# A change to a kernel

A Trainium2 kernel in raw Bass. Each change is traced through the code before it is run; then its result is given, and at the end why.

## The inputs

From the reference program:

~~~python
D_MODEL = 1024
BATCH = 1
SEQ = 1024
DEPTH = 2
N_MIXERS = 3
ROPE_THETA = 500000.0
EPS = 1e-6
BLOCK = 128
A_HEADS = 16
A_KV_HEADS = 4
A_HEAD_DIM = D_MODEL // A_HEADS
A_ROT_DIM = A_HEAD_DIM // 4
A_WINDOW = 128
B_CONV_WIDTH = 3
C_HEADS = 16
C_NOPE_DIM = 64
C_ROPE_DIM = 32
C_V_DIM = 64
C_Q_RANK = 384
C_KV_RANK = 256
D_FF = ((8 * D_MODEL + 767) // 768) * 256
N_LAYERS_A = (DEPTH + N_MIXERS - 1) // N_MIXERS
N_LAYERS_B = (DEPTH + N_MIXERS - 2) // N_MIXERS
N_LAYERS_C = DEPTH // N_MIXERS
kernel_name = 'hybrid_swa_sink_shortconv_mla_swiglu'
_drawn_inputs = setup_inputs
def setup_inputs(seed: int = 0) -> dict:
    key = jax.random.key(seed)
    ks = jax.random.split(key, 24)
    d = D_MODEL
    out_scale = (2 * DEPTH) ** -0.5
    qkv_width = (A_HEADS + 2 * A_KV_HEADS) * A_HEAD_DIM
    dqk = C_NOPE_DIM + C_ROPE_DIM
    return {
        'x': _normal(ks[0], (BATCH, SEQ, d), 1.0),
        'positions': jax.random.randint(ks[1], (BATCH, 1), 0, 4096, dtype=jnp.int32) + jnp.arange(SEQ, dtype=jnp.int32)[None, :],
        'mix_norm': 1.0 + _normal(ks[2], (DEPTH, d), 0.02),
        'ffn_norm': 1.0 + _normal(ks[3], (DEPTH, d), 0.02),
        'a_w_qkv': _normal(ks[4], (N_LAYERS_A, d, qkv_width), d ** -0.5),
        'a_q_norm': 1.0 + _normal(ks[5], (N_LAYERS_A, A_HEAD_DIM), 0.02),
        'a_k_norm': 1.0 + _normal(ks[6], (N_LAYERS_A, A_HEAD_DIM), 0.02),
        'a_sinks': _normal(ks[7], (N_LAYERS_A, A_HEADS), 0.5),
        'a_w_o': _normal(ks[8], (N_LAYERS_A, A_HEADS * A_HEAD_DIM, d), (A_HEADS * A_HEAD_DIM) ** -0.5 * out_scale),
        'b_w_in': _normal(ks[9], (N_LAYERS_B, d, 3 * d), d ** -0.5),
        'b_conv_w': _normal(ks[10], (N_LAYERS_B, B_CONV_WIDTH, d), B_CONV_WIDTH ** -0.5),
        'b_w_out': _normal(ks[11], (N_LAYERS_B, d, d), d ** -0.5 * out_scale),
        'c_w_down': _normal(ks[12], (N_LAYERS_C, d, C_Q_RANK + C_KV_RANK + C_ROPE_DIM), d ** -0.5),
        'c_q_a_norm': 1.0 + _normal(ks[13], (N_LAYERS_C, C_Q_RANK), 0.02),
        'c_kv_a_norm': 1.0 + _normal(ks[14], (N_LAYERS_C, C_KV_RANK), 0.02),
        'c_w_q_up': _normal(ks[15], (N_LAYERS_C, C_Q_RANK, C_HEADS * dqk), C_Q_RANK ** -0.5),
        'c_w_kv_up': _normal(ks[16], (N_LAYERS_C, C_KV_RANK, C_HEADS * (C_NOPE_DIM + C_V_DIM)), C_KV_RANK ** -0.5),
        'c_q_norm': 1.0 + _normal(ks[17], (N_LAYERS_C, dqk), 0.02),
        'c_k_norm': 1.0 + _normal(ks[18], (N_LAYERS_C, dqk), 0.02),
        'c_w_o': _normal(ks[19], (N_LAYERS_C, C_HEADS * C_V_DIM, d), (C_HEADS * C_V_DIM) ** -0.5 * out_scale),
        'f_w_gate_up': _normal(ks[20], (DEPTH, d, 2 * D_FF), d ** -0.5),
        'f_w_down': _normal(ks[21], (DEPTH, D_FF, d), D_FF ** -0.5 * out_scale),
    }
def setup_inputs(seed=0):
    import zlib
    import numpy as np
    out = dict(_drawn_inputs(seed))
    spreads = {}
    factors = {'mix_norm': 3.528, 'ffn_norm': 4.784, 'a_q_norm': 8.0, 'a_k_norm': 8.0, 'a_sinks': 29.915}
    for name, (base, spread) in spreads.items():
        noise = np.random.default_rng([zlib.crc32(name.encode()), seed]).standard_normal(out[name].shape)
        drawn = base * np.exp(spread * noise) if base else spread * noise
        out[name] = jnp.asarray(drawn.astype(out[name].dtype))
    for name, factor in factors.items():
        out[name] = (out[name] * factor).astype(out[name].dtype)
    return out
~~~

## The kernel

This version passes the check below. Parts that the changes do not touch are left out, as marked.

~~~python
import concourse.bass as bass
import numpy as np
from concourse import mybir
F32 = mybir.dt.float32
F32R = mybir.dt.float32r
I32 = mybir.dt.int32
ALU = mybir.AluOpType
ACT = mybir.ActivationFunctionType
AX_X = mybir.AxisListType.X
P = 128
D = 1024
S = 1024
KT = D // P
NBLK = S // P
HALF = 512
# ... lines 16 to 18 left out
HQ, HKV, HD = 16, 4, 64
GRP = HQ // HKV
NQK = HQ + HKV
QKW = NQK * HD
QKVW = (HQ + 2 * HKV) * HD
# ... lines 24 to 26 left out
PIECE = 1024
NEG = -1e30
AHEAD = 3
Q_PIECES = QKVW * D // P // PIECE
# ... lines 31 to 35 left out
class Phase:
# ... lines 37 to 39 left out
        self.after = [v + (n // stages if s < stages else 0) for s, v in enumerate(landed)]
    def piece(self, c, j):
        return c * self.per + (self.base + j)
# ... lines 43 to 48 left out
PH_Q = Phase(0, Q_PIECES, 4, 4, 4, [0, 0, 0, 0])
# ... lines 50 to 76 left out
def pt_count(n, last):
    done = min(n, HKV) + 2 * max(n - HKV, 0)
    return done + (1 if n < HKV or not last else 2)
HEAD_GROUP = (0, 1, 2, None, 3)
HEAD_COLUMNS = (0, 0, 1, 2, 1)
HEADS_USED = (1, 2, 3, 5, 6)
ROUNDS = 6
ROUND_HEADS = (0, 1, 2, 3, 3, 4)
ROUND_TILE = (0, 1, 2, 4, 5, 3)
ROUND_ACT = (1, 4)
def round_count(b, i):
    mine = [r for r in range(ROUNDS) if (r in ROUND_ACT) == (i in ROUND_ACT)]
    return len(mine) * b + mine.index(i) + 1
def rounds_beside(s):
    b, g = s // HKV, s % HKV
    if s >= NBLK * HKV or (g and b + 1 == NBLK):
        return None, None
    return (((b, 5), None), ((b + 1, 0), (b + 1, 1)), ((b + 1, 2), None), ((b + 1, 3), (b + 1, 4)))[g]
def heads_beside(s):
    b, g = s // HKV + 1, s % HKV
# ... lines 97 to 102 stand in the diff
def decoder_kernel(nc, ctx, t, out):
    KB = 1024
    base = (nc.sbuf_base + 127) // 128 * 128
    def sb(name, shape, dt, kb):
        return nc.alloc_sbuf_tensor_at(name, [P] + shape, dt, offset=int(base + kb * KB))
    X = sb("X", [KT, S], F32, 0)
    H = sb("H", [2, KT, S], F32R, 32)
    STG = sb("STG", [4, PIECE], F32, 96)
    WR = sb("WR", [6, 2, PIECE], F32R, 112)
    A = sb("A", [2, 2, S], F32R, 160)
    SG = sb("SG", [2, HALF], F32, 176)
    A32 = sb("A32", [2, HALF], F32, 180)
    BG = sb("BG", [S], F32, 144)
    CG = sb("CG", [S], F32, 148)
    ZC = sb("ZC", [CW - 1 + S], F32, 152)
    YC = sb("YC", [HALF], F32, 157)
    XN = sb("XN", [NBLK, D], F32, 144)
    QKV = sb("QKV", [NBLK, QKVW], F32, 144)
# ... lines 121 to 128 stand in the diff
    RS = sb("RS", [2, HALF], F32, 200)
    NS = sb("NS", [12], F32, 204)
    IDN = sb("IDN", [P], F32, 206)
    ONE = sb("ONE", [P], F32, 206.5)
    GT = sb("GT", [G_ROWS], F32, 207)
    ASQ = sb("ASQ", [2, HALF], F32, 192)
    COS = sb("COS", [NBLK, ROT], F32, 196)
    SIN = sb("SIN", [NBLK, ROT], F32, 196.5)
    MASK = sb("MASK", [3 * P], F32, 197)
    GBC = sb("GBC", [2 * HD + HQ], F32, 198.5)
    RT = sb("RT", [HALF // HD, ROT], F32, 199.125)
    RU = sb("RU", [HALF // HD, ROT], F32, 199.625)
    SSQ = sb("SSQ", [3, NBLK, HALF // HD], F32, 200.125)
# ... lines 142 to 148 stand in the diff
    ROWS = sb("ROWS", [2 * HD + HQ], F32, 203.5)
    POSI = sb("POSI", [P], I32, 204.125)
    POSF = sb("POSF", [P], F32, 204.625)
    GRAW = sb("GRAW", [P], F32, 205.125)
    OUTB = sb("OUTB", [NBLK, D], F32, 32)
    PS = nc.alloc_psum_tensor("PS", [P, 8, HALF], F32)
    def sem(name):
        return ctx.enter_context(nc.semaphore(name))
    s_x = [sem(f"s_x{b}") for b in range(NBLK)]
    s_row, s_pos, s_gain = sem("s_row"), sem("s_pos"), sem("s_gain")
    s_idn0, s_idn, s_one = sem("s_idn0"), sem("s_idn"), sem("s_one")
    s_gt_sb, s_half = sem("s_gt_sb"), sem("s_half")
    stg = [sem(f"stg{s}") for s in range(4)]
    w_hi, w_split, w_used = sem("w_hi"), sem("w_split"), sem("w_used")
    x_tr, x_act, x_dve = sem("x_tr"), sem("x_act"), sem("x_dve")
    n_sq, n_acc, n_ss, n_v, n_r, n_dg, n_bc, n_rs, n_hi, n_lo = (
        sem("n_" + s) for s in "sq acc ss v r dg bc rs hi lo".split())
    t_sq, t_v, t_r = (sem("tok_" + s) for s in "sq v r".split())
    q_done, q_act, q_dve = sem("q_done"), sem("q_act"), sem("q_dve")
# ... lines 168 to 175 stand in the diff
        sem(s) for s in "b_done c_done bc_copied bc_scaled z_halo z_done y_done".split())
    d_done, add_done = sem("d_done"), sem("add_done")
    t_done, t_act, t_dve, s_out = sem("t_done"), sem("t_act"), sem("t_dve"), sem("s_out")
    c_mask0, c_mask, y_step = (sem(s) for s in "c_mask0 c_mask y_step".split())
    def round_target(b, i):
        r = ROUND_TILE[i]
        return QT[:, 4 * r:4 * r + 4, :] if r < 4 else KTT[:, r - 4, :, b % 2, :]
    def angle(i):
        return ANG[:, 0, i, :].rearrange("p (b f) -> p b f", b=NBLK)
    def half(h):
        return slice(h * HALF, (h + 1) * HALF)
    def blk(b):
        return slice(b * P, (b + 1) * P)
# ... lines 189 to 192 left out
    def sync_program(sp):
        def load(ph, c, j, src, cols=None):
            p = ph.piece(c, j)
            if not isinstance(p, int) or p >= AHEAD:
                sp.wait_ge(w_split, p + (1 - AHEAD))
            dst = STG[:, ph.stage(j), :]
            if cols:
                dst = dst.rearrange("p (k n) -> p k n", n=cols)
            sp.dma_start(dst, src).then_inc(stg[ph.stage(j)], 16)
        def columns(w, at, n):
            return w[:, bass.ds(at, n)].rearrange("(k p) n -> p k n", p=P)
        def load_q(c, j):
            rows = w_qkv[j * 2 * P:(j + 1) * 2 * P, c * HALF:(c + 1) * HALF]
            load(PH_Q, c, j, rows.rearrange("(k p) n -> p k n", p=P), HALF)
# ... lines 207 to 210 left out
        sp.dma_start(ROWS[0:1, 0:HD], t["a_q_norm"]).then_inc(s_row, 16)
        sp.dma_start(ROWS[0:1, HD:2 * HD], t["a_k_norm"]).then_inc(s_row, 16)
        sp.dma_start(ROWS[0:1, 2 * HD:2 * HD + HQ], t["a_sinks"]).then_inc(s_row, 16)
        for b in range(NBLK):
            sp.dma_start(XN[:, b, :], x_dram[blk(b), :]).then_inc(s_x[b], 16)
# ... lines 216 to 218 left out
        for n in range(AHEAD, Q_PIECES):
            load_q(n // 4, n % 4)
        sp.wait_ge(r_done, 6 * NBLK)
        for n in range(O_PIECES):
            if n == AHEAD:
                sp.wait_ge(a_sc, NBLK * HKV)
# ... lines 225 to 240 left out
        for b in range(NBLK):
            sp.wait_ge(t_act, b + 1)
            sp.wait_ge(t_dve, b + 1)
            sp.dma_start(out_dram[blk(b), :], OUTB[:, b, :]).then_inc(s_out, 16)
        sp.wait_ge(s_out, 16 * NBLK)
    def split_hi(act, ph, c, j):
# ... lines 247 to 251 left out
        nc.scalar.activation(WR[:, ph.slot(j), 0, :], STG[:, ph.stage(j), :], ACT.Copy).then_inc(w_hi, 1)
    def split_lo(dve, ph, c, j):
        dve.wait_ge(w_hi, ph.piece(c, j) + 1)
        nc.vector.tensor_tensor(WR[:, ph.slot(j), 1, :], STG[:, ph.stage(j), :],
                                WR[:, ph.slot(j), 0, :].bitcast(F32), ALU.subtract).then_inc(w_split, 1)
    def gain(n, k):
        at = (G_FFN if n % 2 else G_MIX) + (n // 2) * KT + k
        return GT[:, at:at + 1]
    def operand_hi(act, n, h, k):
        nc.scalar.activation(H[:, 0, k, half(h)], X[:, k, half(h)], ACT.Copy, scale=gain(n, k)).then_inc(n_hi, 1)
    def operand_lo(dve, n, h, k):
        dve.wait_ge(n_hi, KT * (2 * n + h) + k + 1)
        nc.vector.scalar_tensor_tensor(H[:, 1, k, half(h)], X[:, k, half(h)], gain(n, k),
                                       H[:, 0, k, half(h)].bitcast(F32), ALU.mult, ALU.subtract).then_inc(n_lo, 1)
# ... lines 266 to 276 left out
    def norm_accumulate(pool, n, h):
        i = 2 * (n - 1) + h
        for m in range(1, KT):
# ... lines 280 to 282 left out
            nc.gpsimd.tensor_tensor(ACC[:, h, :], ACC[:, h, :], SQ[:, (7 * i + m - 1) % 2, :], ALU.add).then_inc(n_acc, 1)
# ... lines 284 to 286 left out
    def norm_sum(pe, n, h):
# ... lines 288 to 291 left out
        for j in range(HB):
            mm = nc.tensor.matmul(PS[:, 6, j:j + 1], ACC[:, h, blk(j)], ONE[:, 0:1], start=True, stop=True)
        mm.then_inc(n_ss, 1)
    def norm_mean(dve, n, h):
# ... lines 296 to 299 left out
        nc.vector.tensor_scalar(NS[:, 0:4], PS[:, 6, 0:4], 1.0 / D, EPS, ALU.mult, ALU.add).then_inc(n_v, 1)
    def norm_diagonal(dve, n, h):
# ... lines 302 to 305 left out
        for j in range(HB):
            v = nc.vector.tensor_scalar(DG[:, h, blk(j)], IDN[:], NS[:, 4 + j:5 + j], None, ALU.mult)
        v.then_inc(n_dg, 1)
    def norm_spread(pe, n, h):
# ... lines 310 to 313 left out
        nc.tensor.matmul(PS[:, 7, :], ONE[:], DG[:, h, :], start=True, stop=True).then_inc(n_bc, 1)
    def norm_take(act, n, h):
        act.wait_ge(n_bc, 2 * (n - 1) + h + 1)
        nc.scalar.activation(RS[:, h, :], PS[:, 7, :], ACT.Copy).then_inc(n_rs, 1)
    PASSES = ((0, 0), (0, 1), (1, 0))
    def tensor_program(pe):
# ... lines 320 to 322 left out
        nc.tensor.transpose(PS[:, 7, 0:G_ROWS], GRAW[0:G_ROWS, :], IDN[0:G_ROWS, 0:G_ROWS]).then_inc(c_bc, 1)
        pe.wait_ge(c_pos, 1)
        nc.tensor.transpose(PS[:, 6, 0:NBLK], POSF[0:NBLK, :], IDN[0:NBLK, 0:NBLK]).then_inc(c_bc, 1)
        pe.wait_ge(s_row, 48)
        nc.tensor.matmul(PS[:, 5, 0:2 * HD + HQ], ONE[0:1, :], ROWS[0:1, :], start=True, stop=True).then_inc(c_bc, 1)
        def transpose_x(b):
            pe.wait_ge(s_x[b], 16)
            for q in range(2):
                i = 2 * b + q
                if i >= 4:
                    pe.wait_ge(x_dve if q else x_act, i // 2 - 1)
                for j in range(4):
                    mm = nc.tensor.transpose(PS[:, 4 + i % 4, blk(j)], XN[:, b, blk(4 * q + j)], IDN[:])
                mm.then_inc(x_tr, 1)
# ... lines 337 to 342 stand in the diff
                    pe.wait_ge(n_lo, normed + k + 1)
                for w, a in PASSES:
                    mm = nc.tensor.matmul(
                        PS[:, b, :], H[:, a, k, blk(b)],
                        WR[:, PH_Q.slot(kp), w, (k % 2) * HALF:(k % 2 + 1) * HALF],
                        start=(k == 0 and (w, a) == (0, 0)), stop=(k == KT - 1 and (w, a) == (1, 0)))
            if b == NBLK - 1:
                mm.then_inc(w_used, 1)
            elif kp == 3:
                mm.then_inc(q_done, 1)
        for h in range(2):
            for kp in range(4):
                if h == 0:
                    pe.wait_ge(w_split, PH_Q.piece(0, kp) + 1)
                if (h, kp) == (1, 0):
                    pe.wait_ge(x_act, NBLK)
                    pe.wait_ge(x_dve, NBLK)
                for b in range(h * HB, (h + 1) * HB):
                    qkv_product(0, kp, b, normed=KT * h if b % HB == 0 else None)
# ... lines 362 to 393 stand in the diff
            mm.then_inc(a_sc, 1)
# ... lines 395 to 433 stand in the diff
            i = HB * 2 * h + m
            d = c * 16 + (d0 + i)
            if not (isinstance(d, int) and d < 2):
                pe.wait_ge(add_done, d - 1)
            for j in range(2):
                for w, a in PASSES:
                    mm = nc.tensor.matmul(PS[:, 4 + i % 2, :], WR[:, ph.slot(j0 + j), w, blk(m)],
                                          operand(j, a, h), start=(j == 0 and (w, a) == (0, 0)),
                                          stop=(j == 1 and (w, a) == (1, 0)))
            if i == 15:
                mm.then_inc(w_used, 2)
            else:
                mm.then_inc(d_done, 1)
        def inner(j, a, h):
            return A[:, j, a, half(h)]
        def add_products(ph, c, j0, d0, tiles, norm=None, last=False):
            pe.wait_ge(w_split, ph.piece(c, j0 + 1) + 1)
            for h in range(2):
                pe.wait_ge(a_ready, c * 4 + (2 * tiles + 3 + h))
                for m in range(KT):
                    add_product(ph, c, j0, d0, h, m, inner)
                    if last and h == 1 and m % 2:
                        transpose_out(m // 2)
            if norm is not None:
                norm_sum(pe, norm, 0)
        def transpose_out(b):
            pe.wait_ge(add_done, D_F1 + 16 * F_CHUNKS - (0 if b >= HB else 8))
            for q in range(2):
# ... lines 462 to 467 left out
                for j in range(4):
                    mm = nc.tensor.transpose(PS[:, i % 4, blk(j)], X[:, 4 * q + j, blk(b)], IDN[:])
                mm.then_inc(t_done, 1)
        for c in range(4):
            pe.wait_ge(w_split, PH_O.piece(0, 2 * c + 1) + 1)
            for h in range(2):
                if c == 0:
                    pe.wait_ge(o_lo, n_groups // (2 - h))
# ... lines 476 to 478 left out
        def product(ph, c, j, h, bank, done, norm=None):
            for k in range(KT):
                if norm is not None:
                    pe.wait_ge(n_lo, KT * (2 * norm + h) + k + 1)
                for w, a in PASSES:
                    mm = nc.tensor.matmul(PS[:, bank, :], WR[:, ph.slot(j), w, blk(k)], H[:, a, k, half(h)],
                                          start=(k == 0 and (w, a) == (0, 0)), stop=(k == KT - 1 and (w, a) == (1, 0)))
            mm.then_inc(*((done, 1) if h == 0 else (w_used, 1)))
        def gate_up(l, c, norm=None):
            ph = PH_F[l]
            for j in range(2):
# ... lines 490 to 493 left out
                for u, h in order:
                    if h == 0:
                        pe.wait_ge(w_split, ph.piece(c, 2 * j + u) + 1)
# ... lines 497 to 514 left out
        def gated(c, norm=None):
            for j in range(2):
# ... lines 517 to 520 left out
                for i, h in order:
                    if h == 0:
                        pe.wait_ge(w_split, PH_C.piece(c, 3 * j + i) + 1)
# ... lines 524 to 547 left out
    def scalar_program(act):
        def take_x(b):
            act.wait_ge(x_tr, 2 * b + 1)
            nc.scalar.activation(X[:, 0:4, blk(b)], PS[:, 4 + (2 * b) % 4, :].rearrange("p (k n) -> p k n", n=P),
                                 ACT.Copy).then_inc(x_act, 1)
# ... lines 553 to 571 left out
        split_hi(act, PH_Q, 0, 3)
        for b in range(NBLK):
# ... lines 574 to 576 left out
            nc.scalar.activation(ASQ[:], XN[:, b, :].rearrange("p (j n) -> p j n", j=2), ACT.Square,
                                 accum_out=TOK[:, 0, b:b + 1]).then_inc(t_sq, 1)
        act.wait_ge(c_dve, C_ANGLES)
        nc.scalar.activation(SIN[:, :, 0:ROT // 2], angle(0), ACT.Sin, scale=-1.0).then_inc(c_trig, 1)
# ... lines 581 to 583 left out
        def take_qkv(c, b):
# ... lines 585 to 587 left out
            nc.scalar.activation(QKV[:, b, c * HALF:(c + 1) * HALF], PS[:, b, :], ACT.Copy,
                                 scale=TOK[:, 1, b:b + 1]).then_inc(q_act, 1)
        def square_heads(c, b):
            i = NBLK * c + b
            w = HALF if c < 2 else HKV * HD
            if b % 2:
                act.wait_ge(q_dve, 4 * c + b // 2 + 1)
            else:
                act.wait_ge(q_act, 4 * c + b // 2 + 1)
            if i >= 2:
                act.wait_ge(f_red, i - 1)
            nc.scalar.activation(ASQ[:, i % 2, 0:w], QKV[:, b, HALF * c:HALF * c + w], ACT.Square).then_inc(f_sq, 1)
        for c in range(QKVW // HALF):
            for j in range(4):
                if 4 * c + j > 0 and 4 * c + j + 3 < Q_PIECES:
                    split_hi(act, PH_Q, c, j + 3)
                if c:
                    square_heads(c - 1, 2 * j)
                    square_heads(c - 1, 2 * j + 1)
            for b in range(0, NBLK, 2):
                take_qkv(c, b)
                if c == 2 and b:
                    square_heads(c, b - 2)
# ... lines 611 to 640 stand in the diff
                if n >= 2:
                    act.wait_ge(a_pv, n - 1)
# ... lines 643 to 659 stand in the diff
                out_hi(n - 1)
# ... lines 661 to 668 stand in the diff
            for m in range(KT):
                act.wait_ge(add_done, d0 + KT * h + (KT if norm == 1 and m >= KT - 2 else m + 1))
                operand_hi(act, norm, h, m)
                norm_square(act, norm, h, m)
        for c in range(4):
            split_ahead(split_hi, act, PH_O, 0, 2 * c)
            if c == 3:
# ... lines 676 to 682 left out
        def silu(l, c, j, h):
# ... lines 684 to 687 left out
            nc.scalar.activation(SG[:, h, :], PS[:, h, :], ACT.Silu).then_inc(silu_done, 1)
        def inner_hi_of(c, j, h, done, first):
            act.wait_ge(done, c * 4 + (first + 2 * j + h + 1))
            nc.scalar.activation(A[:, j, 0, half(h)], A32[:, h, :], ACT.Copy).then_inc(a_hi, 1)
        def ffn_chunk(l, c, norm=None, ahead=True):
# ... lines 693 to 703 left out
            if norm is not None:
# ... lines 705 to 708 left out
            if norm is not None:
# ... lines 710 to 715 left out
        def copy_gate(c, j, i, h):
            if h == 0:
                act.wait_ge((b_done, c_done)[i], c * 2 + (j + 1))
            else:
                act.wait_ge(w_used, PH_C.piece(c, 3 * j + i) + 1)
            act.wait_ge(a_ready, c * 4 + (2 * (A_C + j) + h - 1))
            nc.scalar.activation((BG, CG)[i][:, half(h)], PS[:, 2 * i + h, :], ACT.Copy).then_inc(bc_copied, 1)
# ... lines 723 to 746 left out
        for b in range(NBLK):
            act.wait_ge(t_done, 2 * b + 1)
            nc.scalar.activation(OUTB[:, b, 0:HALF], PS[:, (2 * b) % 4, :], ACT.Copy).then_inc(t_act, 1)
    def vector_program(dve):
# ... lines 751 to 756 left out
        nc.vector.tensor_copy(GT[:], PS[:, 7, 0:G_ROWS]).then_inc(s_gt_sb, 1)
        nc.vector.tensor_copy(POST[:], PS[:, 6, 0:NBLK]).then_inc(c_inv, 1)
        nc.vector.tensor_copy(GBC[:, 0:2 * HD], PS[:, 5, 0:2 * HD]).then_inc(c_gbc, 1)
        nc.vector.tensor_scalar(GBC[:, 2 * HD:2 * HD + HQ], PS[:, 5, 2 * HD:2 * HD + HQ], -1.0, None,
                                ALU.mult).then_inc(c_gbc, 1)
        def take_x(b):
            dve.wait_ge(x_tr, 2 * b + 2)
            nc.vector.tensor_copy(X[:, 4:8, blk(b)],
                                  PS[:, 4 + (2 * b + 1) % 4, :].rearrange("p (k n) -> p k n", n=P)).then_inc(x_dve, 1)
# ... lines 766 to 782 left out
        def step(v):
# ... lines 784 to 803 left out
        nc.vector.tensor_scalar(TOK[:, 0, :], TOK[:, 0, :], 1.0 / D, EPS, ALU.mult, ALU.add).then_inc(t_v, 1)
        dve.wait_ge(t_r, 1)
        def take_qkv(c, b):
# ... lines 807 to 810 left out
            nc.vector.tensor_scalar(QKV[:, b, c * HALF:(c + 1) * HALF], PS[:, b, :], TOK[:, 1, b:b + 1], None,
                                    ALU.mult).then_inc(q_dve, 1)
        def mean_heads(c, b):
            i = NBLK * c + b
            n = HALF // HD if c < 2 else HKV
            dve.wait_ge(f_sq, i + 1)
            nc.vector.tensor_reduce(SSQ[:, c, b, 0:n], ASQ[:, i % 2, 0:n * HD].rearrange("p (j n) -> p j n", n=HD),
                                    AX_X, ALU.add).then_inc(f_red, 1)
            dve.wait_ge(f_red, i + 1)
            nc.vector.tensor_scalar(SSQ[:, c, b, 0:n], SSQ[:, c, b, 0:n], 1.0 / HD, EPS,
                                    ALU.mult, ALU.add).then_inc(f_v, 1)
            x = QKV[:, b, HALF * c:HALF * c + n * HD].rearrange("p (j n) -> p j n", n=HD)
            g = HD if c == 2 else 0
            nc.vector.tensor_tensor(x, x, GBC[:, g:g + HD].unsqueeze(1).broadcast_to([P, n, HD]), ALU.mult).then_inc(f_g, 1)
        for c in range(QKVW // HALF):
            for j in range(4):
                if 4 * c + j > 0 and 4 * c + j + 3 < Q_PIECES:
                    split_lo(dve, PH_Q, c, j + 3)
# ... lines 829 to 838 left out
        def heads_lo(b, g):
            dve.wait_ge(qs_hi, 5 * b + g + 1)
            q = HEAD_GROUP[g]
            if q is not None:
                src = QKV[:, b, HD * GRP * q:HD * GRP * (q + 1)].rearrange("p (j n) -> p j n", n=HD)
                s = slice(GRP * q, GRP * (q + 1))
                nc.vector.tensor_tensor(QS[:, s, HD:P], src, QS[:, s, 0:HD].bitcast(F32), ALU.subtract).then_inc(qs_ready, 1)
            else:
                src = QKV[:, b, HD * HQ:QKW].rearrange("p (j n) -> p j n", n=HD)
                src = src.unsqueeze(2).broadcast_to([P, HKV, 2, HD])
                hi = QS[:, HQ:HQ + HKV, :].rearrange("p j (s n) -> p j s n", s=2)
                lo = QS[:, HQ + HKV:HQ + 2 * HKV, :].rearrange("p j (s n) -> p j s n", s=2)
# ... lines 851 to 889 stand in the diff
            heads_lo(0, g)
        for i in range(ROUNDS - 1):
            if i not in ROUND_ACT:
                take_round(0, i)
        dve.wait_ge(c_mask, 2)
        for n in range(-2, n_groups + 2):
            if n >= 2:
                out_lo(n - 2)
            for step in heads_beside(n + 1):
# ... lines 899 to 909 stand in the diff
            i = KT * h + m
            if i == 15:
                dve.wait_ge(w_used, ph.piece(c, last) + 1)
            else:
                dve.wait_ge(d_done, c * 15 + (d0 // 16 * 15 + i + 1))
            nc.vector.tensor_tensor(X[:, m, half(h)], X[:, m, half(h)], PS[:, 4 + i % 2, :], ALU.add).then_inc(add_done, 1)
        def adds(ph, c, last, d0, norm=None, begin=0, beside=()):
            for i in range(begin, 2 * KT + (2 if norm else 0)):
                if i < 2 * KT:
                    add(ph, c, last, d0, i // KT, i % KT)
                if norm and i >= 2:
                    operand_lo(dve, norm, (i - 2) // KT, (i - 2) % KT)
                for at, j in beside:
                    if at == i:
# ... lines 924 to 932 left out
        def inner_lo(c, j, h, tiles):
            dve.wait_ge(a_hi, c * 4 + (2 * (tiles + j) + h + 1))
            nc.vector.tensor_tensor(A[:, j, 1, half(h)], A32[:, h, :], A[:, j, 0, half(h)].bitcast(F32),
                                    ALU.subtract).then_inc(a_ready, 1)
        def scale_gate(l, c, j, h):
            if h == 0:
                dve.wait_ge(g_done, c * 2 + (T_F[l] + j + 1))
            else:
                dve.wait_ge(w_used, PH_F[l].piece(c, 2 * j) + 1)
            dve.wait_ge(n_rs, 4 * l + h + 1)
            nc.vector.tensor_tensor(PS[:, h, :], PS[:, h, :], RS[:, h, :], ALU.mult).then_inc(g_scaled, 1)
        def multiply(l, c, j, h):
# ... lines 945 to 947 left out
            else:
                dve.wait_ge(w_used, PH_F[l].piece(c, 2 * j + 1) + 1)
# ... lines 950 to 953 left out
            nc.vector.tensor_tensor(A32[:, h, :], SG[:, h, :], PS[:, 2 + h, :], ALU.mult).then_inc(mul_done, 1)
# ... lines 955 to 976 left out
        def tap(c, j, i):
            at = G_CONV + i * KT
            return GT[:, bass.ds(c * 2 + (at + j), 1)]
        def convolve(c, j, h, beside=lambda step: None):
            if h == 0:
                dve.wait_ge(u_done, c * 2 + (2 * F_CHUNKS + j + 1))
            else:
                dve.wait_ge(w_used, PH_C.piece(c, 3 * j + 2) + 1)
# ... lines 985 to 990 left out
            nc.vector.tensor_tensor(ZC[:, CW - 1 + h * HALF:CW - 1 + (h + 1) * HALF], CG[:, half(h)],
                                    PS[:, h, :], ALU.mult).then_inc(z_done, 1)
# ... lines 993 to 996 left out
            nc.vector.tensor_scalar(YC[:], z[0], tap(c, j, 0), None, ALU.mult).then_inc(y_step, 1)
            beside(1)
            dve.wait_ge(y_step, c * 12 + (6 * j + 3 * h + 1))
            nc.vector.scalar_tensor_tensor(YC[:], z[1], tap(c, j, 1), YC[:], ALU.mult, ALU.add).then_inc(y_step, 1)
            dve.wait_ge(y_step, c * 12 + (6 * j + 3 * h + 2))
            nc.vector.scalar_tensor_tensor(YC[:], z[2], tap(c, j, 2), YC[:], ALU.mult, ALU.add).then_inc(y_step, 1)
# ... lines 1003 to 1005 left out
            nc.vector.tensor_tensor(A32[:, h, :], BG[:, half(h)], YC[:], ALU.mult).then_inc(y_done, 1)
# ... lines 1007 to 1031 left out
        def take_out(b):
            dve.wait_ge(t_done, 2 * b + 2)
            nc.vector.tensor_copy(OUTB[:, b, HALF:D], PS[:, (2 * b + 1) % 4, :]).then_inc(t_dve, 1)
        for i in range(2 * KT):
            add(PH_F1, F_CHUNKS - 1, 5, D_F1, i // KT, i % KT)
# ... lines 1037 to 1040 left out
    def pool_program(pool):
        nc.gpsimd.memset(IDN[:], 0.0).then_inc(s_idn0, 1)
        pool.wait_ge(s_idn0, 1)
        nc.gpsimd.affine_select(out=IDN[:], in_=IDN[:], compare_op=ALU.not_equal, fill=1.0, base=0,
                                pattern=[[-1, P]], channel_multiplier=1).then_inc(s_idn, 1)
        nc.gpsimd.memset(MASK[:], 0.0).then_inc(c_mask0, 1)
        nc.gpsimd.memset(MH[:], -0.5).then_inc(c_mask0, 1)
        pool.wait_ge(c_mask0, 2)
        nc.gpsimd.affine_select(out=MASK[:, P:2 * P], in_=MASK[:, P:2 * P], compare_op=ALU.is_ge, fill=NEG, base=0,
                                pattern=[[-1, P]], channel_multiplier=1).then_inc(c_mask, 1)
        for at in (0, 2 * P):
            m = nc.gpsimd.affine_select(out=MASK[:, at:at + P], in_=MASK[:, at:at + P], compare_op=ALU.is_gt,
# ... lines 1053 to 1057 left out
        def heads(c, b):
            i = NBLK * c + b
            n = HALF // HD if c < 2 else HKV
            x = QKV[:, b, HALF * c:HALF * c + n * HD].rearrange("p (j n) -> p j n", n=HD)
            pool.wait_ge(f_v, i + 1)
            nc.gpsimd.tensor_tensor(RR[:, c, b, 0:n], SSQ[:, c, b, 0:n], MH[:, 0:n], ALU.pow).then_inc(f_rr, 1)
            pool.wait_ge(f_rr, i + 1)
            pool.wait_ge(f_g, i + 1)
            nc.gpsimd.tensor_tensor(x, x, RR[:, c, b, 0:n].unsqueeze(2).broadcast_to([P, n, HD]), ALU.mult).then_inc(f_qn, 1)
            pool.wait_ge(f_qn, i + 1)
            hr = ROT // 2
            cos = COS[:, b, :].unsqueeze(1).broadcast_to([P, n, ROT])
            sin = [SIN[:, b, s * hr:(s + 1) * hr].unsqueeze(1).broadcast_to([P, n, hr]) for s in range(2)]
            nc.gpsimd.tensor_tensor(RT[:, 0:n, :], x[:, :, 0:ROT], cos, ALU.mult).then_inc(f_ru, 1)
            nc.gpsimd.tensor_tensor(RU[:, 0:n, 0:hr], x[:, :, hr:ROT], sin[0], ALU.mult).then_inc(f_ru, 1)
            nc.gpsimd.tensor_tensor(RU[:, 0:n, hr:ROT], x[:, :, 0:hr], sin[1], ALU.mult).then_inc(f_ru, 1)
            pool.wait_ge(f_ru, 3 * i + 3)
# ... lines 1075 to 1083 stand in the diff
        def both_halves(n):
            for h in range(2):
                norm_accumulate(pool, n, h)
            for h in range(2):
                norm_root(pool, n, h)
        def scale_silu(l):
            pool.wait_ge(n_rs, 4 * l + 2)
            with pool.Fori(0, 2 * F_CHUNKS) as i:
                for h in range(2):
                    pool.wait_ge(silu_done, i * 2 + (2 * T_F[l] + h + 1))
                    nc.gpsimd.tensor_tensor(SG[:, h, :], SG[:, h, :], RS[:, h, :], ALU.mult).then_inc(silu_scaled, 1)
        def scale_gated():
            pool.wait_ge(n_rs, 4)
            with pool.Fori(0, 2 * C_CHUNKS) as i:
                for h in range(2):
                    pool.wait_ge(bc_copied, i * 4 + (h + 1))
                    nc.gpsimd.tensor_tensor(BG[:, half(h)], BG[:, half(h)], RS[:, h, :], ALU.mult).then_inc(bc_scaled, 1)
                for h in range(2):
                    for twice in range(2):
# ... lines 1103 to 1105 left out
                        nc.gpsimd.tensor_tensor(CG[:, half(h)], CG[:, half(h)], RS[:, h, :], ALU.mult).then_inc(bc_scaled, 1)
# ... lines 1107 to 1134 left out
~~~

## The check

Each version is built for the chip and then run in the instruction-level simulator with its race detector on. The run must end, and the outputs must be finite and agree with the reference within bounds. A version can fail by a data race, a semaphore race, a deadlock, NaN or inf, wrong values, a read of memory that it has not written, or a refusal by the build. The simulator fills memory that was never written with NaN and refuses most reads of bytes that still belong to an earlier tile. The race detector takes semaphore waits and drains, with what follows from them, as order. Queue order serves between TensorE's matmuls and transposes, except in the row-tile case below; on another engine it does not order a compute instruction's write after an earlier compute instruction's read, whatever the distance. It also counts as data races, when nothing orders them, two engines on one PSUM bank and 32-partition quadrant, reads included; two matmuls from different row tiles of one tiling mode into one bank and quadrant; and two Pool instructions in which different Q7 cores both read or both write the same 16 partitions, the cores being counted from each operand's start partition. A wait on an engine's compute instruction covers its earlier compute instructions. Most reads of SBUF or PSUM bytes last written under another tensor's name are refused, padding included.

## Change 1, to the kernel above

~~~diff
--- before.py
+++ after.py
@@ -97,6 +97,10 @@
     if s < 0:
         return []
     return [(b, i) for i in ((0, 1), (2,), (3,), (4,))[g]] if b < NBLK else []
+def round_bank(b, i):
+    return i + 4 if b == 0 and i < 4 else 3 if (b, i) == (0, 4) else 4
+def score_bank(n, j):
+    return 1 + (2 * n + j // 2) % 3
 def split_ahead(split, eng, ph, c, j):
     split(eng, ph, c, j + AHEAD)
 G_MIX, G_FFN, G_CONV, G_ROWS = 0, 2 * KT, 4 * KT, 4 * KT + CW * KT
@@ -121,8 +125,9 @@
     QS = sb("QS", [24, P], F32R, 96)
     QT = sb("QT", [HQ, P], F32R, 108)
     KTT = sb("KTT", [2, HKV, 2, P], F32R, 116)
-    PR = sb("PR", [3, GRP, 2 * P], F32, 124)
-    PT = sb("PT", [2, 2, GRP * P], F32, 136)
+    PR = sb("PR", [2, GRP, 2 * P], F32, 124)
+    PT = sb("PT", [2, 2, GRP * P], F32, 132)
+    OT = sb("OT", [2, GRP * HD], F32, 140)
     SQ = sb("SQ", [2, HALF], F32, 192)
     ACC = sb("ACC", [2, HALF], F32, 184)
     DG = sb("DG", [2, HALF], F32, 188)
@@ -142,7 +147,7 @@
     RR = sb("RR", [3, NBLK, HALF // HD], F32, 200.875)
     MH = sb("MH", [HALF // HD], F32, 201.625)
     TOK = sb("TOK", [2, NBLK], F32, 201.75)
-    STAT = sb("STAT", [3, 5, GRP], F32, 205.625)
+    STAT = sb("STAT", [2, 5, GRP], F32, 205.625)
     ANG = sb("ANG", [2, 2, NBLK * ROT // 2], F32, 202.25)
     POST = sb("POST", [NBLK], F32, 203.25)
     INVF = sb("INVF", [ROT // 2], F32, 203.375)
@@ -168,8 +173,8 @@
     c_bc, c_pos, c_dve, c_trig, c_gbc, c_inv = (sem("c_" + s) for s in "bc pos dve trig gbc inv".split())
     f_sq, f_red, f_v, f_g, f_rr, f_qn, f_rot, f_ru = (sem("f_" + s) for s in "sq red v g rr qn rot ru".split())
     qs_hi, qs_ready, r_done, r_act, r_dve = (sem(s) for s in "qs_hi qs_ready r_done r_act r_dve".split())
-    a_sc, a_ttr, a_nm, a_exp, a_den, a_p, a_pt, a_pt_sb, a_pv, o_hi, o_lo = (
-        sem(s) for s in "a_sc a_ttr a_nm a_exp a_den a_p a_pt a_pt_sb a_pv o_hi o_lo".split())
+    a_sc, a_ttr, a_nm, a_exp, a_den, a_pt, a_pt_sb, a_pv, o_tok, o_tr, o_hi, o_lo = (
+        sem(s) for s in "a_sc a_ttr a_nm a_exp a_den a_pt a_pt_sb a_pv o_tok o_tr o_hi o_lo".split())
     g_done, u_done, g_scaled, silu_done, silu_scaled, mul_done, a_hi, a_ready = (
         sem(s) for s in "g_done u_done g_scaled silu_done silu_scaled mul_done a_hi a_ready".split())
     b_done, c_done, bc_copied, bc_scaled, z_halo, z_done, y_done = (
@@ -337,6 +342,8 @@
         pe.wait_ge(c_gbc, 2)
         for b in range(HB):
             transpose_x(b)
+        def columns_copied(c, b):
+            pe.wait_ge(q_dve if b % 2 else q_act, c * 4 + b // 2 + 1)
         def qkv_product(c, kp, b, normed=None):
             for k in (2 * kp, 2 * kp + 1):
                 if normed is not None:
@@ -362,32 +369,43 @@
                 if h == 0 and kp < 2:
                     transpose_x(HB + 2 * kp)
                     transpose_x(HB + 2 * kp + 1)
-        with pe.Fori(1, QKVW // HALF) as c:
+        last = QKVW // HALF - 1
+        for c in range(1, last):
             for kp in range(4):
                 pe.wait_ge(w_split, PH_Q.piece(c, kp) + 1)
                 for b in range(NBLK):
                     if kp == 0:
-                        pe.wait_ge(q_dve if b % 2 else q_act, c * 4 + (b // 2 - 3))
+                        columns_copied(c - 1, b)
                     qkv_product(c, kp, b)
-        pe.wait_ge(q_act, 12)
-        pe.wait_ge(q_dve, 12)
+        for b in range(NBLK):
+            columns_copied(last - 1, b)
+            for kp in range(4):
+                if b == 0:
+                    pe.wait_ge(w_split, PH_Q.piece(last, kp) + 1)
+                qkv_product(last, kp, b)
         def round_trip(b, i):
             pe.wait_ge(qs_ready, 5 * b + ROUND_HEADS[i] + 1)
-            at, last = (b, i - 1) if i else (b - 1, ROUNDS - 1)
-            if at >= 0:
-                pe.wait_ge(r_act if last in ROUND_ACT else r_dve, round_count(at, last))
+            if b == 0:
+                if i == 0:
+                    pe.wait_ge(q_act, 4 * (last + 1))
+                    pe.wait_ge(q_dve, 4 * (last + 1))
+                elif i == 5:
+                    pe.wait_ge(r_dve, round_count(0, 0))
+            else:
+                at, before = (b, i - 1) if i else (b - 1, ROUNDS - 1)
+                pe.wait_ge(r_act if before in ROUND_ACT else r_dve, round_count(at, before))
             for j in range(4):
-                mm = nc.tensor.transpose(PS[:, 0, blk(j)], QS[:, 4 * ROUND_TILE[i] + j, :].bitcast(F32), IDN[:])
+                mm = nc.tensor.transpose(PS[:, round_bank(b, i), blk(j)], QS[:, 4 * ROUND_TILE[i] + j, :].bitcast(F32), IDN[:])
             mm.then_inc(r_done, 1)
         def scores(n):
             b, g = n // HKV, n % HKV
             width = P if b == 0 else 2 * P
             for i in ((0, 3, 4), (1,), (2,), (5,))[g]:
                 pe.wait_ge(r_act if i in ROUND_ACT else r_dve, round_count(b, i))
-            if n >= 2:
-                pe.wait_ge(a_ttr, 4 * (n - 1))
             for j in range(GRP):
-                dst = PS[:, 1 + 2 * (n % 2) + j // 2, (j % 2) * 2 * P:(j % 2) * 2 * P + width]
+                if j % 2 == 0 and 4 * n + j >= 6:
+                    pe.wait_ge(a_ttr, 4 * n + j - 4)
+                dst = PS[:, score_bank(n, j), (j % 2) * 2 * P:(j % 2) * 2 * P + width]
                 for part in range(2):
                     k = KTT[:, part, g, :, :].rearrange("p s n -> p (s n)")[:, 0:width]
                     mm = nc.tensor.matmul(dst, QT[:, GRP * g + j, :], k, start=(part == 0), stop=(part == 1))
@@ -395,39 +413,47 @@
         def slots(b):
             return (0,) if b == 0 else (0, 1)
         def probs_transposed(n):
-            pe.wait_ge(a_p, n + 1)
+            pe.wait_ge(a_exp, n + 1)
             for s in slots(n // HKV):
                 if n > (HKV - 1 if s else 0):
                     pe.wait_ge(a_pt_sb, pt_count(n - 1, s))
-                for i, j in enumerate((0, 2, 1, 3)):
-                    mm = nc.tensor.transpose(PS[:, 5 + s, blk(i)], PR[:, n % 3, j, blk(s)], IDN[:])
+                for j in range(GRP):
+                    mm = nc.tensor.transpose(PS[:, 5 + s, blk(j)], PR[:, n % 2, j, blk(s)], IDN[:])
                 mm.then_inc(a_pt, 1)
         def values(n):
             b, g = n // HKV, n % HKV
             pe.wait_ge(a_pt_sb, pt_count(n, 1))
             if n:
-                pe.wait_ge(o_lo, n)
-            for s in slots(b):
-                of = b if s == b % 2 else b - 1
-                v = QKV[:, of, QKW + HD * g:QKW + HD * (g + 1)]
-                for odd in range(2):
-                    mm = nc.tensor.matmul(PS[HD * odd:HD * (odd + 1), 7, 0:2 * P], v,
-                                          PT[:, n % 2, s, 2 * P * odd:2 * P * (odd + 1)],
+                pe.wait_ge(o_tok, n)
+            for j in range(GRP):
+                for s in slots(b):
+                    of = b if s == b % 2 else b - 1
+                    mm = nc.tensor.matmul(PS[:, 7, HD * j:HD * (j + 1)], PT[:, n % 2, s, blk(j)],
+                                          QKV[:, of, QKW + HD * g:QKW + HD * (g + 1)],
                                           start=(s == 0), stop=(s == slots(b)[-1]))
             mm.then_inc(a_pv, 1)
+        def out_transposed(n):
+            pe.wait_ge(o_tok, n + 1)
+            if n:
+                pe.wait_ge(o_lo, n)
+            for j in range(2):
+                mm = nc.tensor.transpose(PS[:, 0, blk(j)], OT[:, n % 2, blk(j)], IDN[:])
+            mm.then_inc(o_tr, 1)
         n_groups = NBLK * HKV
         for i in range(ROUNDS - 1):
             round_trip(0, i)
         for n in range(-2, n_groups + 1):
+            if 0 <= n < n_groups:
+                probs_transposed(n)
             if n >= 1:
-                probs_transposed(n - 1)
+                out_transposed(n - 1)
             if n + 2 < n_groups:
                 scores(n + 2)
             first, second = rounds_beside(n + 2)
             if first:
                 round_trip(*first)
-            if n >= 1:
-                values(n - 1)
+            if 0 <= n < n_groups:
+                values(n)
             if second:
                 round_trip(*second)
         def add_product(ph, c, j0, d0, h, m, operand):
@@ -611,30 +637,17 @@
                     square_heads(c, b - 1)
         for b in (NBLK - 2, NBLK - 1):
             square_heads(2, b)
-        def heads_hi(b, g):
-            act.wait_ge(f_rot, NBLK * HEAD_COLUMNS[g] + b + 1)
-            if b:
-                act.wait_ge(r_done, ROUNDS * (b - 1) + HEADS_USED[g])
-            q = HEAD_GROUP[g]
-            if q is not None:
-                src = QKV[:, b, HD * GRP * q:HD * GRP * (q + 1)].rearrange("p (j n) -> p j n", n=HD)
-                nc.scalar.activation(QS[:, GRP * q:GRP * (q + 1), 0:HD], src, ACT.Copy).then_inc(qs_hi, 1)
-            else:
-                src = QKV[:, b, HD * HQ:QKW].rearrange("p (j n) -> p j n", n=HD)
-                src = src.unsqueeze(2).broadcast_to([P, HKV, 2, HD])
-                dst = QS[:, HQ:HQ + HKV, :].rearrange("p j (s n) -> p j s n", s=2)
-                nc.scalar.activation(dst, src, ACT.Copy).then_inc(qs_hi, 1)
         def take_round(b, i):
             act.wait_ge(r_done, ROUNDS * b + i + 1)
-            nc.scalar.activation(round_target(b, i), PS[:, 0, :].rearrange("p (j n) -> p j n", n=P),
+            nc.scalar.activation(round_target(b, i), PS[:, round_bank(b, i), :].rearrange("p (j n) -> p j n", n=P),
                                  ACT.Copy).then_inc(r_act, 1)
         def exponentials(n):
             w = P if n < HKV else 2 * P
             act.wait_ge(a_nm, n + 1)
             for j in range(GRP):
-                nc.scalar.activation(PR[:, n % 3, j, 0:w], PR[:, n % 3, j, 0:w], ACT.Exp, scale=-1.0,
-                                     bias=STAT[:, n % 3, 0, j:j + 1], accum_out=STAT[:, n % 3, 2, j:j + 1])
-            nc.scalar.activation(STAT[:, n % 3, 3, :], STAT[:, n % 3, 1, :], ACT.Exp).then_inc(a_exp, 1)
+                nc.scalar.activation(PR[:, n % 2, j, 0:w], PR[:, n % 2, j, 0:w], ACT.Exp, scale=-1.0,
+                                     bias=STAT[:, n % 2, 0, j:j + 1], accum_out=STAT[:, n % 2, 2, j:j + 1])
+            nc.scalar.activation(STAT[:, n % 2, 3, :], STAT[:, n % 2, 1, :], ACT.Exp).then_inc(a_exp, 1)
         def take_probs(n):
             for s in ((0,) if n < HKV else (0, 1)):
                 act.wait_ge(a_pt, pt_count(n, s))
@@ -643,17 +656,15 @@
                 nc.scalar.activation(PT[:, n % 2, s, :], PS[:, 5 + s, :], ACT.Copy).then_inc(a_pt_sb, 1)
         def out_hi(n):
             b, g = n // HKV, n % HKV
-            act.wait_ge(a_pv, n + 1)
-            nc.scalar.activation(H[:, 0, 2 * g:2 * g + 2, blk(b)], PS[:, 7, 0:2 * P].rearrange("p (k n) -> p k n", n=P),
+            act.wait_ge(o_tr, n + 1)
+            nc.scalar.activation(H[:, 0, 2 * g:2 * g + 2, blk(b)], PS[:, 0, 0:2 * P].rearrange("p (k n) -> p k n", n=P),
                                  ACT.Copy).then_inc(o_hi, 1)
         n_groups = NBLK * HKV
-        for g in range(HKV + 1):
-            heads_hi(0, g)
         for i in ROUND_ACT:
             take_round(0, i)
         for n in range(-2, n_groups + 1):
-            if n >= 1:
-                take_probs(n - 1)
+            if 0 <= n < n_groups:
+                take_probs(n)
             if 0 <= n + 1 < n_groups:
                 exponentials(n + 1)
             if n >= 1:
@@ -661,8 +672,6 @@
             for r in rounds_beside(n + 2):
                 if r and r[1] in ROUND_ACT:
                     take_round(*r)
-            for step in heads_beside(n + 2):
-                heads_hi(*step)
             if n >= n_groups - 2:
                 split_hi(act, PH_O, 0, n - (n_groups - 2))
         def finished(norm, h, d0):
@@ -851,39 +860,42 @@
                 nc.vector.tensor_tensor(lo, src, hi.bitcast(F32), ALU.subtract).then_inc(qs_ready, 1)
         def take_round(b, i):
             dve.wait_ge(r_done, ROUNDS * b + i + 1)
-            nc.vector.tensor_copy(round_target(b, i), PS[:, 0, :].rearrange("p (j n) -> p j n", n=P)).then_inc(r_dve, 1)
+            nc.vector.tensor_copy(round_target(b, i), PS[:, round_bank(b, i), :].rearrange("p (j n) -> p j n", n=P)).then_inc(r_dve, 1)
         def scores_masked(n):
             b, g = n // HKV, n % HKV
             w = P if b == 0 else 2 * P
             at = P if b % 2 == 0 else 0
             dve.wait_ge(a_sc, n + 1)
-            if n >= 3:
-                dve.wait_ge(a_pt, pt_count(n - 3, 1))
+            if n >= 2:
+                dve.wait_ge(a_pt, pt_count(n - 2, 1))
             for j in range(GRP):
-                src = PS[:, 1 + 2 * (n % 2) + j // 2, (j % 2) * 2 * P:(j % 2) * 2 * P + w]
+                src = PS[:, score_bank(n, j), (j % 2) * 2 * P:(j % 2) * 2 * P + w]
                 h = 2 * HD + GRP * g + j
                 nc.vector.tensor_tensor_reduce(
-                    out=PR[:, n % 3, j, 0:w], in0=src, in1=MASK[:, at:at + w], scale=-(HD ** -0.5),
+                    out=PR[:, n % 2, j, 0:w], in0=src, in1=MASK[:, at:at + w], scale=-(HD ** -0.5),
                     scalar=GBC[:, h:h + 1], op0=ALU.add, op1=ALU.min,
-                    accum_out=STAT[:, n % 3, 0, j:j + 1]).then_inc(a_ttr, 1)
+                    accum_out=STAT[:, n % 2, 0, j:j + 1]).then_inc(a_ttr, 1)
             dve.wait_ge(a_ttr, 4 * (n + 1))
             sink = GBC[:, 2 * HD + GRP * g:2 * HD + GRP * (g + 1)]
-            nc.vector.tensor_tensor(STAT[:, n % 3, 1, :], STAT[:, n % 3, 0, :], sink, ALU.subtract).then_inc(a_nm, 1)
-        def probs(n):
-            w = P if n < HKV else 2 * P
+            nc.vector.tensor_tensor(STAT[:, n % 2, 1, :], STAT[:, n % 2, 0, :], sink, ALU.subtract).then_inc(a_nm, 1)
+        def denominators(n):
             dve.wait_ge(a_exp, n + 1)
-            nc.vector.tensor_tensor(STAT[:, n % 3, 2, :], STAT[:, n % 3, 2, :], STAT[:, n % 3, 3, :], ALU.add).then_inc(a_den, 1)
+            nc.vector.tensor_tensor(STAT[:, n % 2, 2, :], STAT[:, n % 2, 2, :], STAT[:, n % 2, 3, :], ALU.add).then_inc(a_den, 1)
+        def inverses(n):
             dve.wait_ge(a_den, 2 * n + 1)
-            nc.vector.reciprocal(STAT[:, n % 3, 4, :], STAT[:, n % 3, 2, :]).then_inc(a_den, 1)
+            nc.vector.reciprocal(STAT[:, n % 2, 4, :], STAT[:, n % 2, 2, :]).then_inc(a_den, 1)
+        def out_scaled(n):
+            dve.wait_ge(a_pv, n + 1)
             dve.wait_ge(a_den, 2 * n + 2)
-            for j in range(GRP):
-                v = nc.vector.tensor_scalar(PR[:, n % 3, j, 0:w], PR[:, n % 3, j, 0:w], STAT[:, n % 3, 4, j:j + 1],
-                                            None, ALU.mult)
-            v.then_inc(a_p, 1)
+            if n >= 2:
+                dve.wait_ge(o_tr, n - 1)
+            nc.vector.tensor_tensor(OT[:, n % 2, :].rearrange("p (j n) -> p j n", n=HD),
+                                    PS[:, 7, 0:2 * P].rearrange("p (j n) -> p j n", n=HD),
+                                    STAT[:, n % 2, 4, :].unsqueeze(2).broadcast_to([P, GRP, HD]), ALU.mult).then_inc(o_tok, 1)
         def out_lo(n):
             b, g = n // HKV, n % HKV
             dve.wait_ge(o_hi, n + 1)
-            nc.vector.tensor_tensor(H[:, 1, 2 * g:2 * g + 2, blk(b)], PS[:, 7, 0:2 * P].rearrange("p (k n) -> p k n", n=P),
+            nc.vector.tensor_tensor(H[:, 1, 2 * g:2 * g + 2, blk(b)], PS[:, 0, 0:2 * P].rearrange("p (k n) -> p k n", n=P),
                                     H[:, 0, 2 * g:2 * g + 2, blk(b)].bitcast(F32), ALU.subtract).then_inc(o_lo, 1)
         n_groups = NBLK * HKV
         for g in range(HKV + 1):
@@ -899,11 +911,14 @@
                 heads_lo(*step)
             if 0 <= n + 1 < n_groups:
                 scores_masked(n + 1)
+            if 0 <= n < n_groups:
+                denominators(n)
             for r in rounds_beside(n + 2):
                 if r and r[1] not in ROUND_ACT:
                     take_round(*r)
             if 0 <= n < n_groups:
-                probs(n)
+                inverses(n)
+                out_scaled(n)
             if n >= n_groups - 1:
                 split_lo(dve, PH_O, 0, n - (n_groups - 1))
         def add(ph, c, last, d0, h, m):
@@ -1075,9 +1090,34 @@
             nc.gpsimd.tensor_tensor(x[:, :, 0:ROT], RT[:, 0:n, :], RU[:, 0:n, :], ALU.add).then_inc(f_rot, 1)
             pool.wait_ge(f_rot, i + 1)
         pool.wait_ge(c_trig, 4)
-        for c in range(3):
+        for c in range(2):
             for b in range(NBLK):
                 heads(c, b)
+        def heads_hi(b, g):
+            pool.wait_ge(f_rot, NBLK * HEAD_COLUMNS[g] + b + 1)
+            if b:
+                pool.wait_ge(r_done, ROUNDS * (b - 1) + HEADS_USED[g])
+            q = HEAD_GROUP[g]
+            if q is not None:
+                src = QKV[:, b, HD * GRP * q:HD * GRP * (q + 1)].rearrange("p (j n) -> p j n", n=HD)
+                nc.gpsimd.tensor_copy(QS[:, GRP * q:GRP * (q + 1), 0:HD], src).then_inc(qs_hi, 1)
+            else:
+                src = QKV[:, b, HD * HQ:QKW].rearrange("p (j n) -> p j n", n=HD)
+                src = src.unsqueeze(2).broadcast_to([P, HKV, 2, HD])
+                dst = QS[:, HQ:HQ + HKV, :].rearrange("p j (s n) -> p j s n", s=2)
+                nc.gpsimd.tensor_copy(dst, src).then_inc(qs_hi, 1)
+        pool.wait_ge(w_split, Q_PIECES)
+        heads(2, 0)
+        for g in range(HKV + 1):
+            heads_hi(0, g)
+        heads(2, 1)
+        for g in range(2):
+            heads_hi(1, g)
+        for b in range(2, NBLK):
+            heads(2, b)
+        for s in range(1, NBLK * HKV):
+            for step in heads_beside(s):
+                heads_hi(*step)
         pool.wait_ge(o_lo, NBLK * HKV)
         nc.gpsimd.memset(NS[:, 8:12], -0.5).then_inc(s_half, 1)
         pool.wait_ge(s_half, 1)
~~~

### Trace

1. The diff, hunk by hunk.
- `round_bank`: block 0 uses banks 4, 5, 6, 7 for rounds 0 to 3 and bank 3 for round 4; all others use bank 4. `score_bank`: rotates banks 1, 2, 3.
- SBUF: `PR` shrinks to 2 slots, `PT` moves to 132, `OT` is new at 140, `STAT` has 2 slots.
- Semaphores: `a_p` goes; `o_tok` and `o_tr` come.
- PE: chunk 1 is unrolled, and the last QKV chunk goes block by block over banks 0 to 7. `round_trip`, `scores`, `probs_transposed` and `values` change, `out_transposed` is new on bank 0, and the loop is reordered.
- ACT: `heads_hi` goes; `take_probs(n)` comes one trip earlier; `out_hi` reads bank 0.
- DVE: `probs` becomes `denominators`, `inverses` and `out_scaled`; `out_lo` reads bank 0.
- Pool: `heads(2, b)` is interleaved with `heads_hi`, writing `QS`.

2. SBUF. `PR` is 2·4·256·4 = 8 KiB, 124 to 132. `PT` is 2·2·512·4 = 8 KiB, 132 to 140. `OT` is 2 KiB, 140 to 142. `QKV` starts at 144, so the new places are disjoint. All lie over `WR` bytes; reuse is taken up in step 10.

3. Last QKV chunk. For b = 0..6 `q_done` still rises at kp = 3, in block order; b = 7 gives four `w_used`, 9 to 12. Does bank b get overwritten early? `columns_copied(1, b)` waits for 4 + b//2 + 1 on the engine that takes b, which is that bank's copy. Does it block? Block 0 needs `w_split` 12; piece 11 needs the slot of piece 7, freed by the eighth `w_used`, from chunk 1, which is still kp-outer. Nothing needs `w_used` 9 before chunk 2 ends. Chunk 2's products wait on no chunk 2 copy. For chunk 1 the old count c*4+(b//2-3) is b//2+1, the same number. The waits inside `take_qkv` are left out, but the increments they can see are in the old order with the old totals.

4. Rounds of block 0. (0,0) waits for `q_act` and `q_dve` 12, so all eight banks are read. Rounds 0 to 4 then use five different banks and need no wait between them. (0,5) reuses bank 4 after `r_dve` 1, which is round 0's take. (1,0) waits for (0,5), and later rounds chain on bank 4. Later users of the five banks: `scores(0)` waits for rounds 0, 3, 4, freeing bank 3 before `scores(1)` and bank 7 before `values(0)`; `scores(1)` waits for round 1, and `a_exp` 1 also follows ACT's take of it, freeing bank 5; `scores(2)` waits for round 2, freeing bank 6 before trip 4. Closed.

5. Score banks. Pair q = 2n + j//2 uses bank 1 + q%3, last used by q-3. Its two reductions are complete at `a_ttr` 2(q-3)+2 = 4n+j-4, exactly the wait. n=1, j=2: bank 1, waits 2. n=2, j=0: bank 2, waits 4. n=31, j=2: q=63, bank 1, waits 122; pair 60 ends at 122. The guard `4 * n + j >= 6` starts at q=3. Within a trip DVE starts only at `a_sc` n+1, after both pairs.

6. `PR` and `STAT` with two slots. `scores_masked(n)` rewrites `PR[n%2]` after `a_pt` pt_count(n-2, 1): n=2 waits 1; n=6 waits 4+0+2 = 6, which is both slots of group 4. That transpose waited for `a_exp` n-1, so ACT's bias reads of group n-2 are over. Does ACT overwrite `STAT[.., 2]` while `inverses(n-2)` reads it? `exponentials(n)` waits for `a_nm` n+1, issued on DVE after trip n-2's reciprocal and `out_scaled`; the wait covers earlier DVE instructions. `inverses(n)` rewrites `STAT[.., 4]` after `a_den` 2n+1, whose instruction follows `out_scaled(n-2)`. DVE's own read-after-write pairs all have waits, as the Trainium skill requires (VectorE: DVE Perf Modes): `a_ttr`, `a_den` 2n+1 and `a_den` 2n+2.

7. Values and output. `PT[.., blk(j)]` is keys by tokens, and V is keys by 64, so bank 7 gets tokens by 64 per head. Each head's `start=(s == 0)` clears written bits over the whole bank; does that damage earlier heads? The Trainium skill says first_mm clears bits, not data (PSUM – Partial Sum Buffer), and each head's pair is finished before the next begins. Heads 0..3 fill columns 0..255. `out_scaled` has one PSUM and one SBUF input, and multiplies by 1/sum per token, the right partition. Transposing `OT[blk(j)]` gives rows for heads 2j and 2j+1, so tile 2g+j in `H` matches the old layout. The running minimum includes the negated sink, so unnormalised exponentials do not exceed 1.

8. Ownership of banks 7 and 0, and of `OT`. `values(n)` waits `o_tok` n, the previous read of bank 7. `out_transposed(n)` waits `o_lo` n; `out_lo` follows `o_hi`, so ACT and DVE do not meet on bank 0. `out_scaled(n)` waits `o_tr` n-1, the transpose of n-2 from the same `OT` slot. `PT` keeps its `a_pv` n-1 wait. First reads of `OT` follow `o_tok`. Closed.

9. Is there a cycle? PE trip n: `probs_transposed(n)` needs exponentials from ACT trip n-1; `out_transposed(n-1)` needs DVE trip n-1, whose `out_scaled(n-1)` needs values of PE trip n-1, and `o_lo` n-1 from the head of DVE trip n. `scores(n+2)` needs `a_ttr` up to 4n+6, the first half of DVE trip n's `scores_masked(n+1)`, which precedes `out_scaled(n)`. That `scores_masked` needs `a_sc` n+2 and `a_pt` of n-1, both PE trip n-1. `values(n)` needs ACT's `take_probs(n)`, first in ACT trip n. DVE takes rounds before `out_scaled`; could it wait for a `second` round that PE issues after values? The seconds are rounds 1 and 4, both in `ROUND_ACT`; DVE's rounds 0, 2, 3, 5 are all `first`. ACT's wait for a second comes last in its trip. No cycle. Ends: PE trip 32 does `out_transposed(31)`, ACT trip 32 `out_hi(31)`, DVE trip 33 `out_lo(31)`.

10. Pool. `pool.wait_ge(w_split, Q_PIECES)` is 12: all lows are done, and each low waited for `w_hi`, so both readers of `STG` are finished before `QS` is written there. `heads(2, 0)` raises `f_rot` to 17, which `heads_hi(0, 3)` needs. `heads_hi(1, 0)` waits `r_done` 1, which needs only `qs_hi` 1 through DVE and the QKV copies; no ACT or DVE chunk 2 work printed waits for the pool's later `heads(2, b)`. The i order stays 16, 17, 18..23, so the `f_ru` and `f_rot` counts hold. `qs_hi` order is (0,0..4), (1,0), (1,1), then s = 1.., matching DVE's 5b+g+1. DVE's `heads_lo(b, 4)` needs `r_done` 6b, reached four trips before. All operands are in SBUF from partition 0, so no Q7 core crosses into another's partitions. The copy writes F32R; that Pool rounds it as ACT did the Trainium skill does not say, but the low part is the difference from the stored value, and the type is that of DVE's other F32R outputs.

11. Handing bytes back. PH_O loads wait `r_done` 48, after the last `QS` read, and the fourth waits `a_sc` 32 for `QT`. The slot formula is left out. Every group's `PR`, `PT` and `OT` reads by PE precede `o_tr` 32, waited by ACT's `out_hi(31)` before its trip 32 split; DVE's trip 32 split follows `a_pv` 32. With slots from 112 upward, pieces 0 and 1 hit only `QT`, `KTT` and, for the low of piece 1, `PR[0]`, all finished by then. Products on banks 4 and 5 follow `o_lo`, `scores(31)`'s round waits and `values(31)`'s `a_pt_sb` wait.

12. Weighing. No fault was found. The riskiest new access is the two-slot `PR` rewrite by DVE, closed by `dve.wait_ge(a_pt, pt_count(n - 2, 1))`; next is bank 0, closed by `pe.wait_ge(o_lo, n)`. The remaining doubt is the Pool copy into F32R and the unprinted waits. The forecast is a pass.

Verdict before the run: it passes the check (chance of passing: 87 in 100).

### Result

The version passed the check.

## Why change 1 passed

A near version failed with a data race:

~~~text
PsumBankConflict: PSUM bank conflict (core 0): Activation READ(PS) and the earlier PE WRITE(PS) both use PSUM bank 7, partitions 0-31, and nothing orders them: the earlier instruction is PE instruction #733 and engine Activation is only synchronized with PE instructions through #717.
Prior Instruction I-5535 :  PE Matmult out=[dt.float32@PS_set+3776:[[4096, 128], [1, 64]]] in=[dt.float32@QKV_61_set+1344:[[12288, 128], [1, 64]], dt.float32@PT_66_set+1408:[[2048, 128], [1, 128]]] start_tensor_calc=True stop_tensor_calc=True tile_size=(128, 128) tile_position=(0, 0)  update:S[a_pv]++1
[cut]
~~~

From that version to this one:

~~~diff
--- before.py
+++ after.py
@@ -99,5 +99,7 @@
     return [(b, i) for i in ((0, 1), (2,), (3,), (4,))[g]] if b < NBLK else []
 def round_bank(b, i):
-    return i + 3 if b == 0 and 0 < i < 5 else 0
+    return i + 4 if b == 0 and i < 4 else 3 if (b, i) == (0, 4) else 4
+def score_bank(n, j):
+    return 1 + (2 * n + j // 2) % 3
 def split_ahead(split, eng, ph, c, j):
     split(eng, ph, c, j + AHEAD)
@@ -401,8 +403,8 @@
             for i in ((0, 3, 4), (1,), (2,), (5,))[g]:
                 pe.wait_ge(r_act if i in ROUND_ACT else r_dve, round_count(b, i))
-            if n >= 2:
-                pe.wait_ge(a_ttr, 4 * (n - 1))
             for j in range(GRP):
-                dst = PS[:, 1 + 2 * (n % 2) + j // 2, (j % 2) * 2 * P:(j % 2) * 2 * P + width]
+                if j % 2 == 0 and 4 * n + j >= 6:
+                    pe.wait_ge(a_ttr, 4 * n + j - 4)
+                dst = PS[:, score_bank(n, j), (j % 2) * 2 * P:(j % 2) * 2 * P + width]
                 for part in range(2):
                     k = KTT[:, part, g, :, :].rearrange("p s n -> p (s n)")[:, 0:width]
@@ -436,5 +438,5 @@
                 pe.wait_ge(o_lo, n)
             for j in range(2):
-                mm = nc.tensor.transpose(PS[:, 7, 2 * P + P * j:2 * P + P * (j + 1)], OT[:, n % 2, blk(j)], IDN[:])
+                mm = nc.tensor.transpose(PS[:, 0, blk(j)], OT[:, n % 2, blk(j)], IDN[:])
             mm.then_inc(o_tr, 1)
         n_groups = NBLK * HKV
@@ -656,5 +658,5 @@
             b, g = n // HKV, n % HKV
             act.wait_ge(o_tr, n + 1)
-            nc.scalar.activation(H[:, 0, 2 * g:2 * g + 2, blk(b)], PS[:, 7, 2 * P:4 * P].rearrange("p (k n) -> p k n", n=P),
+            nc.scalar.activation(H[:, 0, 2 * g:2 * g + 2, blk(b)], PS[:, 0, 0:2 * P].rearrange("p (k n) -> p k n", n=P),
                                  ACT.Copy).then_inc(o_hi, 1)
         n_groups = NBLK * HKV
@@ -868,5 +870,5 @@
                 dve.wait_ge(a_pt, pt_count(n - 2, 1))
             for j in range(GRP):
-                src = PS[:, 1 + 2 * (n % 2) + j // 2, (j % 2) * 2 * P:(j % 2) * 2 * P + w]
+                src = PS[:, score_bank(n, j), (j % 2) * 2 * P:(j % 2) * 2 * P + w]
                 h = 2 * HD + GRP * g + j
                 nc.vector.tensor_tensor_reduce(
@@ -894,5 +896,5 @@
             b, g = n // HKV, n % HKV
             dve.wait_ge(o_hi, n + 1)
-            nc.vector.tensor_tensor(H[:, 1, 2 * g:2 * g + 2, blk(b)], PS[:, 7, 2 * P:4 * P].rearrange("p (k n) -> p k n", n=P),
+            nc.vector.tensor_tensor(H[:, 1, 2 * g:2 * g + 2, blk(b)], PS[:, 0, 0:2 * P].rearrange("p (k n) -> p k n", n=P),
                                     H[:, 0, 2 * g:2 * g + 2, blk(b)].bitcast(F32), ALU.subtract).then_inc(o_lo, 1)
         n_groups = NBLK * HKV
~~~

The near version broke at the PSUM bank that receives the transposed output. On PE, trip n issues `out_transposed(n - 1)` and then `values(n)`. ACT's `out_hi(n - 1)` waits only for `o_tr`, and `values(n)` waits for `o_tok`, which says nothing about that ACT read. The two may therefore overlap and need different banks or a wait covering that read.

The near version put the transpose in bank 7, columns 256 to 511, beside the value products in columns 0 to 255. Its message names a PE write with `update:S[a_pv]++1` at PS+3776, which is 7·512+192: head 3 of `values`, bank 7. The operands, `QKV_61_set+1344` and `PT_66_set+1408`, are those of group 1. The Activation read is `out_hi(0)`: after `out_transposed(0)` PE issues 8 matmuls of `scores(3)`, 4 round transposes and 4 matmuls of `values(1)`, which are the 16 instructions #718 to #733, so ACT's wait reaches only that transpose. Disjoint columns do not help: the check states, and the Trainium skill (PSUM – Partial Sum Buffer) agrees, that conflicts go by bank and 32-partition quadrant.

Here the transpose writes `PS[:, 0, blk(j)]`, and `out_hi` and `out_lo` read bank 0. Bank 0 is free because `round_bank` now avoids it. Rounds after the first five use bank 4, which is free because `score_bank` keeps scores in banks 1 to 3, with `pe.wait_ge(a_ttr, 4 * n + j - 4)` guarding each reuse.

Within bank 0, `pe.wait_ge(o_lo, n)` holds the next transpose until DVE's read, itself after ACT's, is finished. After round 3 of block 0, bank 7 is left for the rest of the attention to `values` and `out_scaled`, ordered by `pe.wait_ge(o_tok, n)` and `dve.wait_ge(a_pv, n + 1)`.

The trace in hindsight. The forecast was right. Step 8 decided it: bank 7 goes with `o_tok`, bank 0 with `o_lo`. Steps 4 and 5 support it by showing the rounds and scores clear of bank 0. No conclusion proved false here, but step 2 sends the reuse of `WR` bytes to step 10, which treats only `STG`; the first writes there by `take_round` and `scores_masked` follow `r_done` or `a_sc`, which PE raises after its last QKV product.

Step 12 ranked the `PR` rewrite as riskiest and bank 0 next; the near version's run shows the bank placement as a real danger. Step 3 rested on the unseen slot formula for "the slot of piece 7" and on the left-out waits of `take_qkv`; step 11 assumed "slots from 112 upward". The pass shows that the left-out waits gave no deadlock or detected race, and that the Pool copy into F32R is accepted by the build and accurate enough in the simulator. It settles nothing about the chip.

To carry over. When an added PE transpose is read by one engine while the next group's matmuls may already run, check that its output has a PSUM bank of its own or a wait covering that read; disjoint columns of one bank and quadrant are not enough.
